# A change to a kernel

A Trainium2 kernel in raw Bass. Each change is traced through the code before it is run; then its result is given, and at the end why.

## The inputs

From the reference program:

~~~python
D_MODEL = 1024
BATCH = 1
SEQ = 256
DEPTH = 2
GRID_W = 64
CTX_LEN = 256
FNET_GROUPS = 4
FNET_GROUP_DIM = 128
FNET_WIDTH = FNET_GROUPS * FNET_GROUP_DIM
NA_HEADS = 8
NA_HEAD_DIM = 64
NA_WIDTH = NA_HEADS * NA_HEAD_DIM
NA_KH = 8
NA_KW = 16
NA_SCALE = NA_HEAD_DIM ** -0.5
MLA_HEADS = 8
MLA_Q_LORA = 256
MLA_KV_LORA = 128
MLA_NOPE_DIM = 64
MLA_ROPE_DIM = 32
MLA_V_DIM = 64
MLA_WIDTH = MLA_HEADS * MLA_V_DIM
MLA_SCALE = (MLA_NOPE_DIM + MLA_ROPE_DIM) ** -0.5
ATTN_BLOCK = 128
ROPE_BASE = 10000.0
N_BRANCH = 3
BRANCH_DIM = 512
FFN_HIDDEN = -(-8 * D_MODEL // (3 * 256)) * 256
NORM_EPS = 1e-5
DEEPNORM_ALPHA = (2 * DEPTH) ** 0.25
DEEPNORM_BETA = (8 * DEPTH) ** -0.25
IN_SIZES = (FNET_WIDTH, NA_WIDTH, NA_WIDTH, NA_WIDTH, MLA_Q_LORA, MLA_KV_LORA, MLA_ROPE_DIM, N_BRANCH * D_MODEL)
IN_DIM = int(sum(IN_SIZES))
IN_OFFSETS = [int(v) for v in np.cumsum(IN_SIZES)[:-1]]
N_MIXERS = 2
N_LAYERS_A = (DEPTH + N_MIXERS - 1) // N_MIXERS
LRU_WIDTH = D_MODEL
def setup_inputs(seed=0):
    out = dict(first_inputs(seed))
    for name, value in second_inputs(seed + 1).items():
        if name != "x":
            out[name + "_2"] = value
    return out
def setup_inputs(seed=0):
    import zlib
    import numpy as np
    out = dict(_drawn_inputs(seed))
    spreads = {}
    factors = {'c_ctx': 3.597,
     'b_mod': 3.173,
     'mla_q_norm_g': 8.0,
     'mla_kv_norm_g': 8.0,
     'w_qr': 4.685,
     'na_rpb': 8.0,
     'norm_mix_g_2': 3.459,
     'lru_b_y_2': 8.0,
     'lru_b_in_2': 6.433,
     'lru_conv_b_2': 5.9,
     'lru_b_a_2': 8.0,
     'lru_b_x_2': 8.0,
     'lru_b_out_2': 22.759,
     'norm_ffn_g_2': 3.703,
     'pool_scale_2': 4.201}
    for name, (base, spread) in spreads.items():
        noise = np.random.default_rng([zlib.crc32(name.encode()), seed]).standard_normal(out[name].shape)
        drawn = base * np.exp(spread * noise) if base else spread * noise
        out[name] = jnp.asarray(drawn.astype(out[name].dtype))
    for name, factor in factors.items():
        out[name] = (out[name] * factor).astype(out[name].dtype)
    return out
~~~

## The kernel

This version passes the check below. Parts that the changes do not touch are left out, as marked.

~~~python
from contextlib import ExitStack
import numpy as np
import concourse.bass as bass
from concourse import mybir
F32 = mybir.dt.float32
F32R = mybir.dt.float32r
ALU = mybir.AluOpType
ACT = mybir.ActivationFunctionType
AX = mybir.AxisListType
P = 128
D = 1024
KT = D // P
SEQ = 256
CTX = 256
TOK = SEQ + CTX
GRID_W = 64
# ... lines 17 to 22 left out
ALPHA = 4 ** 0.25
FFN = 2816
FFN2 = 4096
RPB_RUN = 5 * 31 + GRID_W
C_ID, C_COS, C_SIN, C_WIN, C_ROT, C_SEL = 0, 128, 384, 640, 704, 736
# ... lines 28 to 50 left out
    for half in range(2):
# ... lines 52 to 56 left out
    col = np.arange(P) % GRID_W
# ... lines 58 to 71 left out
    for half in range(2):
        rows = slice(half * P, half * P + P)
        at = C_DFT + 256 + half * SEQ
# ... lines 75 to 89 left out
        self.count = {n: 0 for n in own}
        self.turn, self.stride = None, {}
        self.bank = {}
    def s(self, name):
        return self.start[name]
    def value(self, name, value):
        if self.turn is not None and self.stride.get(name):
            assert value > 0, (name, value)
            return self.turn * self.stride[name] + value
        assert value > 0 or self.dry, (name, value)
        return value
    def at(self, name, further=0):
        return self.value(name, self.start[name] + further)
    def own(self, name):
        return self.value(name, self.count[name])
    def up(self, name, by=1):
        assert name in self.names, name
        self.count[name] += by
        return self.sems[name]
# ... lines 109 to 117 left out
def build(nc, A, out, const):
# ... lines 119 to 129 left out
    X = sb("X", [P, KT, TOK])
    AH = sb("AH", [P, KT, TOK], F32R)
    AL = sb("AL", [P, KT, TOK], F32R)
    SH = sb("SH", [P, 4, KT, P], F32R)
    SL = sb("SL", [P, 4, KT, P], F32R)
    RAW = [sb(f"RAW{p}", [P, KT, 2 * P]) for p in range(2)]
    SIDE = sb("SIDE", [P, KT, 512])
    YH = sb("YH", [P, 4, TOK], F32R)
    YL = sb("YL", [P, 4, TOK], F32R)
    MACC = sb("MACC", [P, KT, TOK])
    VEC = sb("VEC", [P, 4, P])
    MODT = sb("MODT", [P, 4, 48, 3])
    CC = sb("CC", [P, KT, 32])
    CON = sb("CON", [P, C_KEEP])
    ONES = sb("ONES", [P, P])
    MODROW = sb("MODROW", [P, 512])
    DER = sb("DER", [P, 12, KT])
    SM = sb("SM", [P, 16])
    REG = offset[0]
    def reg(name, at, shape, dt=F32):
        return sb(name, shape, dt, at=REG + 4 * at)
    FT = reg("FT", 0, [P, 4, TOK])
    U = reg("U", 2048, [P, 2, 4, 256])
    DFT = reg("DFT", 4096, [P, 1280])
# ... lines 154 to 157 left out
    RPB = reg("RPB", 10240, [P, HEADS, RPB_RUN])
# ... lines 159 to 163 left out
    CQ = reg("CQ", 11264, [P, 2, TOK])
# ... lines 165 to 167 left out
    PR = reg("PR", 10240, [P, 2, TOK])
    PTS = reg("PTS", 11264, [P, 2, 4, 256])
    GATE = reg("GATE", 11264, [P, 4, TOK])
# ... lines 171 to 182 left out
    XIN = nc.alloc_sbuf_tensor_at("XIN", [P, 4, D], F32, offset=16512 + 16384 * 5 + 16384 * 3)
    VROWS = reg("VROWS", 8192, [P, 4, P])
# ... lines 185 to 198 left out
    sem = {n: stack.enter_context(nc.semaphore(n)) for names in OWN.values() for n in names}
    Y8H, Y8L = (y[:, :, :].rearrange("p a b -> p (a b)").rearrange("p (k n) -> p k n", k=KT) for y in (YH, YL))
    IDENT = CON[:, C_ID:C_ID + P]
# ... lines 202 to 223 left out
    class Side:
        def __init__(self, mat, chunk, per_turn=0):
            self.mat, self.chunk, self.per_turn = mat, chunk, per_turn
        def at(self, K):
            return self.chunk if not self.per_turn or K.turn is None else K.turn * self.per_turn + self.chunk
# ... lines 229 to 237 left out
        def pe_rows(self, e, K, j):
            e.wait_ge(sem["side_loaded"], K.at("side_loaded", 16 * (j + 1)))
            if K.s("side_added") + j:
                e.wait_ge(sem["side_added"], K.at("side_added", j))
            for b in (4, 5):
                reader, count = K.bank[b]
                e.wait_ge(sem[reader], K.value(reader, count))
            for k in range(KT):
                g = k % 4
                ins = e.matmul(PS[4][32 * g:32 * g + 32, :], CC[:, k, :], SIDE[:, k, :], start=k < 4, stop=k >= 4)
            ins.then_inc(K.up("side_rows"), 1)
        def act(self, e, K, j):
            e.wait_ge(sem["side_rows"], K.at("side_rows", j + 1))
            e.activation(MODROW[:, :], PS[4][:, :], ACT.Copy).then_inc(K.up("side_row_copied"), 1)
        def pe_turn(self, e, K, j):
            e.wait_ge(sem["side_row_copied"], K.at("side_row_copied", j + 1))
            for q in range(4):
                ins = e.matmul(PS[5][:, 3 * q:3 * q + 3], MODROW[:, q * P:(q + 1) * P], CON[:, C_SEL:C_SEL + 3],
                               start=True, stop=True)
            ins.then_inc(K.up("side_turned"), 1)
            for b in (4, 5):
                K.bank[b] = ("side_added", K.s("side_added") + j + 1)
        def dve(self, e, K, j):
            e.wait_ge(sem["side_turned"], K.at("side_turned", j + 1))
            c = self.at(K)
            name, first = bmod[self.mat]
# ... lines 264 to 266 left out
            bias = VEC[:, t, bass.ds(4 * c + (r + first), 4)] if dyn else VEC[:, t, r + first + 4 * c:r + first + 4 * c + 4]
            ps = PS[5][:, 0:12].rearrange("p (q v) -> p q v", v=3)
# ... lines 269 to 280 left out
        def act(self, e, K):
            for j, s in enumerate(self.sides):
                s.act(e, K, j)
# ... lines 284 to 288 left out
    class Unit:
        kt = KT
        func = ACT.Copy
        offs = (0, P, 0, P)
        read = "aaaa"
        rhs = (AH, AL)
        tokens = (0, TOK)
        nxt = None
        ready = None
# ... lines 298 to 304 stand in the diff
            self.tokens = tokens or self.tokens
            self.offs = offs or self.offs
            self.rhs = rhs or self.rhs
# ... lines 308 to 313 stand in the diff
            return self.tokens
        def sp(self, e, K):
            for p in range(2):
                if K.s("products"):
                    e.wait_ge(sem["weight_low"], K.at("weight_low", 2 * p - 6))
                e.dma_start(RAW[p][:, 0:self.kt, :], self.src(K, p)).then_inc(K.up(f"pair{p}_loaded", 16), 16)
            if self.side:
                self.side.sp(e, K, 0)
        def split_act(self, e, K, m, ahead):
            p = m // 2
            e.wait_ge(sem[f"pair{p}_loaded"], K.at(f"pair{p}_loaded", (32 if ahead else 16)))
            kt, o = self.kt, self.offs[m]
            e.activation(SH[:, m, 0:kt, :], RAW[p][:, 0:kt, o:o + P], ACT.Copy).then_inc(K.up("weight_high"), 1)
        def split_dve(self, e, K, m, ahead):
            p = m // 2
            e.wait_ge(sem["weight_high"], K.at("weight_high", m + 1))
# ... lines 330 to 355 stand in the diff
                    fa += 1
                    K.bank[m] = ("act_read", fa)
                else:
                    fd += 1
                    K.bank[m] = ("dve_read", fd)
        def moving(self, m, k, c0, c1):
            return self.rhs[0][:, k, c0:c1], self.rhs[1][:, k, c0:c1]
        def freed(self, m):
# ... lines 364 to 374 stand in the diff
                if self.nxt:
# ... lines 376 to 382 stand in the diff
        def read_act(self, e, K, m):
            pass
        def read_dve(self, e, K, m):
            pass
    class First(SideOnly):
        def __init__(self, unit):
            self.unit = unit
# ... lines 390 to 392 left out
        def act(self, e, K):
            for m in range(4):
                self.unit.split_act(e, K, m, False)
# ... lines 396 to 404 left out
    class Copied(Columns):
        read = "aaaa"
        def read_act(self, e, K, m):
            c0, c1 = self.wide(m)
            e.activation(self.dst(m), PS[m][:, 0:c1 - c0], self.func, scale=self.scale).then_inc(K.up("act_read"), 1)
# ... lines 410 to 417 left out
    class Values(Columns):
        read = "aaaa"
        hold = True
        def pe(self, e, K):
            for m in range(4):
                e.wait_ge(sem["weight_low"], K.at("weight_low", m - 3))
            for t in range(4):
                reader, count = K.bank[t]
                e.wait_ge(sem[reader], K.value(reader, count))
                for k in range(KT):
                    xh, xl = (a[:, k, t * P:(t + 1) * P] for a in (AH, AL))
                    e.matmul(PS[t][:, :], xh, SH[:, :, k, :], start=k == 0, stop=False)
                    e.matmul(PS[t][:, :], xh, SL[:, :, k, :], start=False, stop=False)
                    ins = e.matmul(PS[t][:, :], xl, SH[:, :, k, :], start=False, stop=k == KT - 1)
                ins.then_inc(K.up("products"), 1)
# ... lines 433 to 438 left out
    class Branch(Columns):
        kt = 4
        read = "dddd"
        rhs = (YH, YL)
        def read_dve(self, e, K, m):
            c0, c1 = self.tokens
            i = self.half * 4 + m
            acc, gate, ps = MACC[:, i, c0:c1], GATE[:, m, c0:c1], PS[m][:, 0:c1 - c0]
            e.wait_ge(sem["act_read"], K.at("act_read", -4 + m + 1))
            if self.b == 0:
                e.tensor_tensor(acc, ps, gate, ALU.mult).then_inc(K.up("dve_read"), 1)
                return
            tmp = HT[:, m % 2, c0:c1]
            e.tensor_tensor(tmp, ps, gate, ALU.mult).then_inc(K.up("dve_read"), 1)
            e.wait_ge(sem["dve_read"], K.own("dve_read"))
            e.tensor_tensor(acc, acc, tmp, ALU.add).then_inc(K.up("dve_done"), 1)
            e.wait_ge(sem["dve_done"], K.own("dve_done"))
            if self.b == 2:
                e.tensor_copy(HH[:, i, c0:c1], acc).then_inc(K.up("dve_done"), 1)
                e.wait_ge(sem["dve_done"], K.own("dve_done"))
                e.tensor_tensor(HL[:, i, c0:c1], acc, HH[:, i, c0:c1].bitcast(F32), ALU.subtract) \
                    .then_inc(K.up("hidden_low"), 1)
    def stats_pool(e, K, first, tiles, c0, c1, mean, ready):
        for n, k in enumerate(tiles):
            e.wait_ge(sem[ready], K.at(ready, n + 1))
            z = X[:, k, c0:c1]
            if first and n == 0:
                if mean:
                    e.tensor_copy(S1[:, c0:c1], z).then_inc(K.up("pool_done"), 1)
                e.tensor_tensor(S2[:, c0:c1], z, z, ALU.mult).then_inc(K.up("pool_done"), 1)
                e.wait_ge(sem["pool_done"], K.own("pool_done"))
            else:
                if mean:
                    e.tensor_tensor(S1[:, c0:c1], S1[:, c0:c1], z, ALU.add).then_inc(K.up("pool_done"), 1)
                e.tensor_tensor(SQ[:, c0:c1], z, z, ALU.mult).then_inc(K.up("pool_done"), 1)
                e.wait_ge(sem["pool_done"], K.own("pool_done"))
                e.tensor_tensor(S2[:, c0:c1], S2[:, c0:c1], SQ[:, c0:c1], ALU.add).then_inc(K.up("pool_done"), 1)
                e.wait_ge(sem["pool_done"], K.own("pool_done"))
    class Residual(Columns):
        read = "dddd"
        stats = True
        def read_dve(self, e, K, m):
            i = self.tile0 + m
            c0, c1 = self.tokens
            if self.bias:
                tmp = HT[:, m % 2, 0:SEQ]
                e.tensor_scalar(tmp, PS[m][:, 0:SEQ], vec(self.bias, i), self.scale(0, i), ALU.add, ALU.mult) \
                    .then_inc(K.up("dve_done"), 1)
                e.wait_ge(sem["dve_done"], K.own("dve_done"))
                e.tensor_tensor(X[:, i, 0:SEQ], X[:, i, 0:SEQ], tmp, ALU.add).then_inc(K.up("dve_read"), 1)
                return
            for s, c in enumerate(range(c0, c1, SEQ)):
                ins = e.scalar_tensor_tensor(out=X[:, i, c:c + SEQ], in0=PS[m][:, c:c + SEQ], scalar=self.scale(s, i),
                                             in1=X[:, i, c:c + SEQ], op0=ALU.mult, op1=ALU.add)
                ins.then_inc(K.up("dve_read" if c + SEQ == c1 else "dve_done"), 1)
        def dve(self, e, K):
            if self.prep:
                self.prep(e, K)
            super().dve(e, K)
        def pool(self, e, K):
            if self.stats:
                c0, c1 = self.tokens
                stats_pool(e, K, self.first, range(self.tile0, self.tile0 + 4), c0, c1, self.mean,
                           "dve_read")
    class UpGated(Columns):
        read = "aadd"
        def src(self, K, p):
            w = rows(A["w_ffn_gate" if p == 0 else "w_ffn_up"][self.layer])
            if self.per_turn and K.turn is not None:
                return w[:, :, bass.ds(K.turn * self.per_turn + self.col, 256)]
            return w[:, :, self.col:self.col + 256]
        def read_act(self, e, K, m):
            if m < 2:
                c0, c1 = self.tokens
                e.wait_ge(sem["dve_read"], K.at("dve_read", m - 1))
                e.activation(SG[:, m, c0:c1], PS[m][:, 0:c1 - c0], ACT.Silu).then_inc(K.up("act_read"), 1)
        def read_dve(self, e, K, m):
            if m < 2:
                return
            c0, c1 = self.tokens
            j = m - 2
            h = self.h0 + j
            e.wait_ge(sem["act_read"], K.at("act_read", j + 1))
            e.tensor_tensor(HT[:, j, c0:c1], PS[m][:, 0:c1 - c0], SG[:, j, c0:c1], ALU.mult).then_inc(K.up("dve_read"), 1)
            e.wait_ge(sem["dve_read"], K.own("dve_read"))
            e.tensor_copy(HH[:, h, c0:c1], HT[:, j, c0:c1]).then_inc(K.up("dve_done"), 1)
            e.wait_ge(sem["dve_done"], K.own("dve_done"))
            e.tensor_tensor(HL[:, h, c0:c1], HT[:, j, c0:c1], HH[:, h, c0:c1].bitcast(F32), ALU.subtract) \
                .then_inc(K.up("hidden_low"), 1)
            e.wait_ge(sem["hidden_low"], K.own("hidden_low"))
    class UpSquared(Columns):
        read = "dddd"
        tokens = (0, SEQ)
        def read_act(self, e, K, m):
            e.activation(SG4[:, m, :], PS[m][:, 0:SEQ], ACT.Relu).then_inc(K.up("act_read"), 1)
        def read_dve(self, e, K, m):
            h = self.h0 + m
            e.wait_ge(sem["act_read"], K.at("act_read", m + 1))
            ht = HT4[:, m, :]
            e.scalar_tensor_tensor(out=ht, in0=PS[m][:, 0:SEQ], scalar=0.0, in1=SG4[:, m, :], op0=ALU.max,
                                   op1=ALU.mult).then_inc(K.up("dve_read"), 1)
            e.wait_ge(sem["dve_read"], K.own("dve_read"))
            e.tensor_copy(HH[:, h, 0:SEQ], ht).then_inc(K.up("dve_done"), 1)
            e.wait_ge(sem["dve_done"], K.own("dve_done"))
            e.tensor_tensor(HL[:, h, 0:SEQ], ht, HH[:, h, 0:SEQ].bitcast(F32), ALU.subtract).then_inc(K.up("hidden_low"), 1)
    SG4 = SG[:, :, :].rearrange("p a b -> p (a b)").rearrange("p (m n) -> p m n", n=SEQ)
    HT4 = HT[:, :, :].rearrange("p a b -> p (a b)").rearrange("p (m n) -> p m n", n=SEQ)
# ... lines 546 to 552 stand in the diff
                return w[:, bass.ds(K.turn * self.per_turn + self.krow, self.kt), c:c + 256]
            return w[:, self.krow:self.krow + self.kt, c:c + 256]
    class Norm:
        def __init__(self, tokens=(0, TOK), mean=True, write_x=True, to="a", eps=LN_EPS, stats=False, prep=None,
                     g=None, b=None, sc=None, sh=None):
            self.tokens, self.mean, self.write_x, self.to, self.eps = tokens, mean, write_x, to, eps
            self.stats = stats
            self.prep, self.g, self.b, self.sc, self.sh = prep, g, b, sc, sh
        def sp(self, e, K):
            pass
        def pe(self, e, K):
            c0, c1 = self.tokens
            e.wait_ge(sem["pool_done"], K.at("pool_done"))
            for b in (4, 5):
                reader, count = K.bank[b]
                e.wait_ge(sem[reader], K.value(reader, count))
# ... lines 569 to 573 left out
        def dve(self, e, K):
# ... lines 575 to 581 left out
                e.tensor_scalar(MU[:, c0:c1], PS[4][:, 0:n], 1.0 / D, None, ALU.mult).then_inc(K.up("dve_done"), 1)
                e.wait_ge(sem["dve_done"], K.own("dve_done"))
                e.tensor_tensor(var, MU[:, c0:c1], MU[:, c0:c1], ALU.mult).then_inc(K.up("dve_done"), 1)
                e.wait_ge(sem["dve_done"], K.own("dve_done"))
                e.scalar_tensor_tensor(out=var, in0=PS[5][:, 0:n], scalar=1.0 / D, in1=var, op0=ALU.mult,
                                       op1=ALU.subtract).then_inc(K.up("dve_done"), 1)
                e.wait_ge(sem["dve_done"], K.own("dve_done"))
# ... lines 589 to 593 left out
            e.wait_ge(sem["dve_done"], K.own("dve_done"))
# ... lines 595 to 600 left out
                    e.tensor_tensor(t, X[:, k, c0:c1], MU[:, c0:c1], ALU.subtract).then_inc(K.up("dve_done"), 1)
                    e.wait_ge(sem["dve_done"], K.own("dve_done"))
# ... lines 603 to 606 left out
            for k in range(KT):
                if k + 1 < KT:
                    centre(k + 1)
                if self.to == "a":
                    e.wait_ge(sem["modulated"], K.at("modulated", k + 1))
                    a = A32[:, k % 2, c0:c1]
                    e.tensor_copy(AH[:, k, c0:c1], a).then_inc(K.up("dve_done"), 1)
                    e.wait_ge(sem["dve_done"], K.own("dve_done"))
                    e.tensor_tensor(AL[:, k, c0:c1], a, AH[:, k, c0:c1].bitcast(F32), ALU.subtract) \
                        .then_inc(K.up("input_low"), 1)
        def act(self, e, K):
# ... lines 618 to 620 left out
            for k in range(KT):
# ... lines 622 to 626 left out
                if self.to == "a":
                    if k >= 2:
                        e.wait_ge(sem["input_low"], K.at("input_low", k - 1))
# ... lines 630 to 633 left out
                    for s, c in enumerate(range(c0, c1, SEQ)):
                        last = c + SEQ == c1
                        at = c - c0
                        e.activation(A32[:, k % 2, c:c + SEQ], src[:, at:at + SEQ], ACT.Identity,
                                     bias=self.sh(s, k), scale=self.sc(s, k)) \
                            .then_inc(K.up("modulated" if last else "act_done"), 1)
# ... lines 640 to 653 left out
    class LoadTransform(Load):
        def act(self, e, K):
            e.wait_ge(sem["input_low"], K.at("input_low"))
            if K.s("products"):
                e.wait_ge(sem["products"], K.at("products"))
                e.wait_ge(sem["hidden_low"], K.at("hidden_low"))
            e.dma_start(DFT[:, :], const[:, C_DFT:C_DFT + 1280]).then_inc(K.up("constants_loaded", 16), 16)
    class LoadRpb(Load):
        def __init__(self, layer):
            self.layer = layer
        def act(self, e, K):
            e.wait_ge(sem["dve_read"], K.at("dve_read"))
            e.wait_ge(sem["products"], K.at("products"))
            flat = A["na_rpb"].rearrange("l h a b -> (l h a b)")
            for r in range(2):
                first = flat.offset + self.layer * 3720 + 464 - (10 - r) * 31 - 15 - 63
                src = bass.AP(flat.tensor, first, [[1, GRID_W], [465, HEADS], [1, RPB_RUN]])
                e.dma_start(RPB[64 * r:64 * r + 64, :, :], src).then_inc(K.up("rpb_loaded", 16), 16)
    class LoadLatentWeights(Load):
        def __init__(self, layer):
            self.layer = layer
        def act(self, e, K):
            e.wait_ge(sem["side_rows"], K.at("side_rows"))
            w_uq, w_qr = (A[n][self.layer].rearrange("(k p) (h c) -> p k h c", p=P, h=HEADS) for n in ("w_uq", "w_qr"))
            for k in range(2):
                e.dma_start(W96[:, k, :, 0:64], w_uq[:, k]).then_inc(K.up("latent_w_loaded", 16), 16)
                e.dma_start(W96[:, k, :, 64:96], w_qr[:, k]).then_inc(K.up("latent_w_loaded", 16), 16)
            e.dma_start(WUK, A["w_uk"][self.layer]).then_inc(K.up("latent_w_loaded", 16), 16)
            e.dma_start(WUV, A["w_uv"][self.layer]).then_inc(K.up("latent_w_loaded", 16), 16)
    class LoadWindows(Load):
        def act(self, e, K):
            e.wait_ge(sem["dve_read"], K.at("dve_read"))
            e.wait_ge(sem["products"], K.at("products"))
            e.wait_ge(sem["hidden_low"], K.at("hidden_low"))
            src = const[:, C_POOL:C_ALL].rearrange("p (g n) -> p g n", g=4)
            e.dma_start(PINV[:, :, :], src).then_inc(K.up("constants_loaded", 16), 16)
    class Fourier:
# ... lines 691 to 695 left out
        def pe(self, e, K):
            e.wait_ge(sem["act_read"], K.at("act_read"))
            e.wait_ge(sem["constants_loaded"], K.at("constants_loaded"))
            for b in (4, 5, 6, 7):
                reader, count = K.bank[b]
                e.wait_ge(sem[reader], K.value(reader, count))
            for s in range(self.streams):
                for tt in range(2):
                    for gp in range(2):
# ... lines 705 to 708 left out
                        for g in range(2):
                            ins = e.matmul(PS[4 + b][:, 256 * g:256 * g + 256],
# ... lines 711 to 713 left out
                for gp in range(2):
                    e.wait_ge(sem["features_copied"], K.at("features_copied", 4 * s + 4))
                    for g in range(2):
                        for tt in range(2):
# ... lines 718 to 720 left out
                            ins = e.matmul(y, u[:, P:2 * P], DFT[:, 768 + tt * SEQ:768 + (tt + 1) * SEQ],
# ... lines 722 to 727 left out
        def act(self, e, K):
            for s in range(self.streams):
                for tt in range(2):
                    for gp in range(2):
                        n = 4 * s + 2 * tt + gp
                        e.wait_ge(sem["features_done"], K.at("features_done", n + 1))
                        if s:
                            e.wait_ge(sem["tokens_done"], K.at("tokens_done", 2 * s))
                        e.activation(U[:, tt, 2 * gp:2 * gp + 2, :], PS[4 + 2 * tt + gp][:, :].rearrange(
                      "p (g n) -> p g n", g=2), ACT.Copy).then_inc(K.up("features_copied"), 1)
                for gp in range(2):
                    e.wait_ge(sem["tokens_done"], K.at("tokens_done", 2 * s + gp + 1))
                    e.activation(YH[:, 2 * gp:2 * gp + 2, s * SEQ:(s + 1) * SEQ],
                                 PS[4 + gp][:, :].rearrange("p (g n) -> p g n", g=2), ACT.Copy) \
                        .then_inc(K.up("branch_high"), 1)
# ... lines 743 to 761 left out
    class Attention:
# ... lines 763 to 777 left out
        def pe(self, e, K):
            V = NV if self.kind == "na" else MV
# ... lines 780 to 874 left out
                    e.wait_ge(sem["dve_done"], K.own("dve_done"))
# ... lines 876 to 882 left out
                e.wait_ge(sem["dve_done"], K.own("dve_done"))
# ... lines 884 to 947 left out
        def act(self, e, K):
            nq = self.nq
            e.wait_ge(sem["act_read"], K.own("act_read"))
            for t in range(2):
                e.activation(SQ3[:, t, 0:nq], CQ[:, t, 0:nq], ACT.Square).then_inc(K.up("act_done"), 1)
            e.activation(SQ3[:, 2, :], CKV[:, :], ACT.Square).then_inc(K.up("act_done"), 1)
            e.wait_ge(sem["var_done"], K.at("var_done", 1))
            e.activation(RT[:, 0, 0:nq], RT[:, 0, 0:nq], ACT.Sqrt).then_inc(K.up("root_done"), 1)
            e.activation(RT[:, 1, :], RT[:, 1, :], ACT.Sqrt).then_inc(K.up("root_done"), 1)
            for h in range(HEADS):
                e.wait_ge(sem["qkv_done"], K.at("qkv_done", 2 * h + 1))
                e.activation(Q96[0:96, h, 0:nq], PS[4 + 2 * (h % 2)][0:96, 0:nq], ACT.Copy, scale=MLA_SCALE) \
                    .then_inc(K.up("queries_copied"), 1)
            for t in range(4):
                e.wait_ge(sem["qkv_done"], K.at("qkv_done", 17 + t))
                if t == 0:
                    e.wait_ge(sem["squares_summed"], K.at("squares_summed", 1))
                    e.wait_ge(sem["latent_normed"], K.at("latent_normed", 3))
                e.activation(MV[:, t, :], PS[4 + 2 * (t % 2)][:, :], ACT.Copy).then_inc(K.up("queries_copied"), 1)
# ... lines 967 to 974 left out
            e.tensor_tensor(SM_ROPE[64:96, 0, :], PS[6][64:96, 0:SEQ], SIN, ALU.mult).then_inc(K.up("dve_done"), 1)
            e.wait_ge(sem["dve_done"], K.own("dve_done"))
            e.tensor_tensor(KR[64:96, 0:SEQ], KR[64:96, 0:SEQ], COS, ALU.mult).then_inc(K.up("dve_done"), 1)
            e.wait_ge(sem["dve_done"], K.own("dve_done"))
            e.tensor_tensor(KR[64:96, 0:SEQ], KR[64:96, 0:SEQ], SM_ROPE[64:96, 0, :], ALU.add) \
                .then_inc(K.up("dve_done"), 1)
            e.wait_ge(sem["dve_done"], K.own("dve_done"))
# ... lines 982 to 986 left out
            e.wait_ge(sem["dve_done"], K.own("dve_done"))
# ... lines 988 to 1003 left out
                e.wait_ge(sem["dve_done"], K.own("dve_done"))
                e.tensor_tensor(q, q, cos, ALU.mult).then_inc(K.up("dve_done"), 1)
                e.wait_ge(sem["dve_done"], K.own("dve_done"))
# ... lines 1007 to 1012 left out
        def act(self, e, K):
            e.dma_start(CON[:, :], const[:, 0:C_KEEP]).then_inc(K.up("constants_loaded", 16), 16)
            e.wait_ge(sem["dve_done"], K.at("dve_done", 1))
            for name, n in VECTORS:
                t, r = place[name]
                src = A[name].rearrange(DIMS[len(A[name].shape)]).rearrange("(n p) -> n p", p=P)
                e.dma_start(VROWS[r:r + n, t, :], src).then_inc(K.up("constants_loaded", 16), 16)
            e.dma_start(XIN[:, 0:2, :], A["x"][0].rearrange("(t p) d -> p t d", p=P)).then_inc(K.up("tokens_loaded", 16), 16)
            e.dma_start(XIN[:, 2:4, :], A["ctx"][0].rearrange("(t p) d -> p t d", p=P)) \
                .then_inc(K.up("tokens_loaded", 16), 16)
            e.wait_ge(sem["copied_out"], K.at("copied_out", 1))
            e.wait_ge(sem["dve_done"], K.at("dve_done", 4))
            for v, name in enumerate(("c", "c_ctx", "c_2")):
                e.activation(CC[:, :, v], vec(name, 0, 8), ACT.Silu).then_inc(K.up("silu_done"), 1)
        def dve(self, e, K):
            e.memset(VROWS[:, :, :], 0.0).then_inc(K.up("dve_done"), 1)
            e.wait_ge(sem["dve_done"], K.own("dve_done"))
# ... lines 1030 to 1061 left out
        def act(self, e, K):
            e.wait_ge(sem["lambda_done"], K.at("lambda_done"))
            e.wait_ge(sem["act_read"], K.own("act_read"))
            for k in range(KT):
                e.activation(LT[:, k, :], LA[:, k, :], ACT.Tanh, scale=DER[:, 7, k:k + 1]).then_inc(K.up("act_done"), 1)
            e.wait_ge(sem["act_done"], K.own("act_done"))
            for k in range(KT):
                e.activation(LA[:, k, :], LA[:, k, :], ACT.Exp, scale=DER[:, 6, k:k + 1]).then_inc(K.up("decay_done"), 1)
            e.wait_ge(sem["one_minus_a2"], K.at("one_minus_a2", 1))
            e.activation(LT[:, :, :], LT[:, :, :], ACT.Sqrt).then_inc(K.up("decay_done"), 1)
        def dve(self, e, K):
            e.wait_ge(sem["act_read"], K.at("act_read"))
            e.tensor_tensor(GI[:, :, :], GI[:, :, :], XC[:, :, :], ALU.mult).then_inc(K.up("dve_done"), 1)
            e.wait_ge(sem["dve_done"], K.own("dve_done"))
            e.wait_ge(sem["decay_done"], K.at("decay_done", KT))
            e.tensor_tensor(XC[:, :, :], LA[:, :, :], LA[:, :, :], ALU.mult).then_inc(K.up("dve_done"), 1)
            e.wait_ge(sem["dve_done"], K.own("dve_done"))
# ... lines 1079 to 1082 left out
            e.tensor_tensor(GI[:, :, :], GI[:, :, :], LT[:, :, :], ALU.mult).then_inc(K.up("dve_done"), 1)
            e.wait_ge(sem["dve_done"], K.own("dve_done"))
# ... lines 1085 to 1087 left out
            e.wait_ge(sem["dve_done"], K.own("dve_done"))
            e.tensor_tensor(XC[:, :, :], XC[:, :, :], GB[:, :, :], ALU.mult).then_inc(K.up("dve_done"), 1)
            e.wait_ge(sem["dve_done"], K.own("dve_done"))
            e.tensor_copy(AH[:, :, 0:SEQ], XC[:, :, :]).then_inc(K.up("dve_done"), 1)
            e.wait_ge(sem["dve_done"], K.own("dve_done"))
# ... lines 1093 to 1104 left out
                e.wait_ge(sem["dve_done"], K.own("dve_done"))
# ... lines 1106 to 1109 left out
            e.wait_ge(sem["dve_done"], K.own("dve_done"))
# ... lines 1111 to 1113 left out
                e.wait_ge(sem["dve_done"], K.own("dve_done"))
            e.tensor_copy(Y8H[:, i, :], xc).then_inc(K.up("dve_done"), 1)
            e.wait_ge(sem["dve_done"], K.own("dve_done"))
            e.tensor_tensor(Y8L[:, i, :], xc, Y8H[:, i, :].bitcast(F32), ALU.subtract).then_inc(K.up("hidden_low"), 1)
    class Blocks(Columns):
        kt = 2
        tokens = (0, SEQ)
        ready = ("hidden_low", False)
        def src(self, K, p):
            return rows(self.w[2 * self.u + p])
        def moving(self, m, k, c0, c1):
            i = 2 * (2 * self.u + m // 2) + k
            return Y8H[:, i, :], Y8L[:, i, :]
# ... lines 1127 to 1134 left out
    class Pooling:
# ... lines 1136 to 1138 left out
        def dve(self, e, K):
            e.memset(PS1[:, :, 0:16], 0.0).then_inc(K.up("dve_done"), 1)
            e.wait_ge(sem["dve_done"], K.own("dve_done"))
            e.memset(PS2[:, :, 0:16], 0.0).then_inc(K.up("dve_done"), 1)
            e.wait_ge(sem["dve_done"], K.own("dve_done"))
            e.wait_ge(sem["x_normed"], K.at("x_normed"))
            e.wait_ge(sem["constants_loaded"], K.at("constants_loaded"))
            last = 16 + SEQ
            src = None
            for g in range(4):
# ... lines 1149 to 1151 left out
                if g == 0:
                    e.tensor_copy(PS2[:, :, 16:last], PA[:, :, :]).then_inc(K.up("dve_done"), 1)
                    e.wait_ge(sem["dve_done"], K.own("dve_done"))
# ... lines 1155 to 1157 left out
                e.wait_ge(sem["dve_done"], K.own("dve_done"))
# ... lines 1159 to 1161 left out
                e.wait_ge(sem["dve_done"], K.own("dve_done"))
                e.tensor_tensor(PA[:, lo:lo + 2, :], o[:, lo:lo + 2, 16:last], PA[:, lo:lo + 2, :],
                                ALU.subtract).then_inc(K.up("dve_done"), 1)
                e.wait_ge(sem["dve_done"], K.own("dve_done"))
                e.tensor_copy(Y8H[:, lo:lo + 2, :], PA[:, lo:lo + 2, :]).then_inc(K.up("dve_done"), 1)
                e.wait_ge(sem["dve_done"], K.own("dve_done"))
                e.tensor_tensor(Y8L[:, lo:lo + 2, :], PA[:, lo:lo + 2, :], Y8H[:, lo:lo + 2, :].bitcast(F32),
                                ALU.subtract).then_inc(K.up("hidden_low"), 1)
                e.wait_ge(sem["hidden_low"], K.own("hidden_low"))
    class Finish:
        def pool(self, e, K):
            pass
        def pe(self, e, K):
            for b in range(4):
                reader, count = K.bank[b]
                e.wait_ge(sem[reader], K.value(reader, count))
            e.wait_ge(sem["x_normed"], K.at("x_normed"))
            for t in range(2):
                for half in range(2):
                    for j in range(4):
                        ins = e.transpose(PS[2 * t + half][:, j * P:(j + 1) * P],
                                          OUTT[:, 4 * half + j, t * P:(t + 1) * P], IDENT)
                    ins.then_inc(K.up("x_turned"), 1)
# ... lines 1185 to 1188 left out
        def act(self, e, K):
            for n in range(1, 4, 2):
                e.wait_ge(sem["x_turned"], K.at("x_turned", n + 1))
                e.activation(OUTS[:, n // 2, 512:1024], PS[n][:, :], ACT.Copy).then_inc(K.up("act_done"), 1)
# ... lines 1193 to 1199 left out
    class LruConst:
# ... lines 1201 to 1203 left out
        def dve(self, e, K):
            lam = vec("lru_lambda_2", 0, 8)
            w, z, y, q, m = (DER[:, j, :] for j in (8, 9, 10, 11, 5))
            def st(ins):
                ins.then_inc(K.up("dve_done"), 1)
                e.wait_ge(sem["dve_done"], K.own("dve_done"))
# ... lines 1210 to 1226 left out
        def act(self, e, K):
            e.wait_ge(sem["lambda_done"], K.at("lambda_done", 1))
            e.activation(DER[:, 8, :], DER[:, 8, :], ACT.Exp, scale=-1.0).then_inc(K.up("silu_done"), 1)
    def prep_ln(gname, bname, row, alpha, mat, chunk_sc, streams):
        def f(e, K):
            e.tensor_scalar(DER[:, 0, :], vec(gname, row, 8), alpha, None, ALU.mult).then_inc(K.up("dve_done"), 1)
            e.tensor_scalar(DER[:, 1, :], vec(bname, row, 8), alpha, None, ALU.mult).then_inc(K.up("dve_done"), 1)
# ... lines 1234 to 1243 left out
                e.tensor_scalar(DER[:, 4 + s, :], mod(mat, chunk, s), 1.0, None, ALU.add).then_inc(K.up("dve_done"), 1)
                e.wait_ge(sem["dve_done"], K.own("dve_done"))
# ... lines 1246 to 1251 left out
            e.wait_ge(sem["dve_done"], K.own("dve_done"))
# ... lines 1253 to 1255 left out
        e.tensor_tensor(DER[:, 3, :], mod(3, 2, 2), vec("pool_scale_2", 0, 8), ALU.mult).then_inc(K.up("dve_done"), 1)
        e.wait_ge(sem["dve_done"], K.own("dve_done"))
    seq = []
    wi = [A["w_in"][l] for l in range(2)]
    def sides(layer):
        return iter(SIDES[layer])
    SIDES = {
# ... lines 1263 to 1270 stand in the diff
    start = Start()
    seq.append(start)
    seq.append(SideOnly(Side(0, 0)))
    seq.append(("loop", 3, [SideOnly(Side(0, 1, 1))]))
    for l in range(2):
        N = TOK if l == 0 else SEQ
        streams = N // SEQ
        tok = (0, N)
        it = sides(l)
        if l == 0:
            seq.append(Norm(tokens=tok, g=lambda k: DER[:, 0, k:k + 1], b=lambda k: DER[:, 1, k:k + 1],
# ... lines 1282 to 1288 stand in the diff
        seq.append(Fourier(streams))
        def merge(b):
            for half in range(2):
                g0 = 2464 + b * D + half * 512
                seq.append(Copied(w=wi[l], cols=(g0, g0 + 256), tokens=tok, side=next_side(it), func=ACT.Sigmoid,
                                  dst=lambda m, N=N: GATE[:, m, 0:N]))
                seq.append(Branch(w=A["w_branch"][l][b], cols=(half * 512, half * 512 + 256), tokens=tok, b=b,
                                  half=half, ready=("branch_low", False)))
        merge(0)
        seq.append(Copied(w=wi[l], cols=(512, 768), tokens=tok, side=next_side(it), scale=NA_SCALE,
                          dst=lambda m, N=N: NQ[:, m, 0:N]))
        seq.append(Copied(w=wi[l], cols=(1024, 1280), side=next_side(it), dst=lambda m: NK[:, m, :]))
        seq.append(LoadRpb(l))
        seq.append(Values(w=wi[l], cols=(1536, 1792), side=next_side(it)))
# ... lines 1303 to 1307 left out
        seq.append(LoadLatentWeights(l))
        seq.append(small)
        seq.append(Latent(l, N))
        seq.append(Attention("mla", streams))
        merge(2)
        for half in range(2):
            seq.append(Residual(w=A["w_out"][l], cols=(half * 512, half * 512 + 256), tokens=tok, rhs=(HH, HL),
                                ready=("hidden_low", False), side=next_side(it), tile0=4 * half, first=half == 0,
                                scale=lambda s, i: DER[:, 4 + s, i:i + 1], prep=prep_gain(l, 2, streams) if half == 0 else None))
        seq.append(Norm(tokens=tok, g=lambda k: DER[:, 0, k:k + 1], b=lambda k: DER[:, 1, k:k + 1],
                        sc=lambda s, k: DER[:, 2 + s, k:k + 1], sh=lambda s, k, l=l: mod(l, 3, s, k),
                        prep=prep_ln("ln1_g", "ln1_b", 8 * l, ALPHA, l, 4, streams)))
# ... lines 1320 to 1338 stand in the diff
                        to=None if final else "a", stats=final,
                        prep=prep_ln("ln2_g", "ln2_b", 8 * l, 1.0 if final else ALPHA, None if final else 1, 1, 2)))
    lat = (0, SEQ)
    def rms(gname, row, mat, chunk, **kw):
        return Norm(tokens=lat, mean=False, write_x=False, eps=RMS_EPS, sc=lambda s, k: DER[:, 2, k:k + 1],
# ... lines 1344 to 1362 stand in the diff
    seq.append(LruConst())
    seq.append(Lru())
    seq += [Residual(w=A["lru_w_out_2"][0], cols=(half * 512, half * 512 + 256), tokens=lat, tile0=4 * half,
                     first=half == 0, mean=False, bias="lru_b_out_2", ready=("input_low", True),
                     scale=lambda s, i: mod(2, 2, 2, i)) for half in range(2)]
    seq.append(rms("norm_ffn_g_2", 0, 2, 3))
    mlp(0)
    seq.append(rms("norm_mix_g_2", 8, 3, 0, to="pool"))
    seq.append(LoadWindows())
    seq.append(Pooling())
    pool_units = [PoolBlocks(w=A["pool_w_2"][0], u=u, tile0=4 * u, first=u == 0, mean=False, prep=prep_pool if u == 0 else None,
# ... lines 1374 to 1377 left out
    seq.append(Norm(tokens=lat, mean=False, write_x=False, eps=RMS_EPS, to="out", g=lambda k: vec("final_norm_g_2", k)))
# ... lines 1379 to 1385 left out
    units = [s for turns, g in groups for s in g if isinstance(s, Unit)]
# ... lines 1387 to 1416 left out
def write_programs(groups, sems, nc, stack):
    starts, strides, banks = count_signals(groups, sems)
    def program(engine, eng):
        K = Counts(eng, sems, OWN[engine])
        for gi, (turns, sections) in enumerate(groups):
# ... lines 1422 to 1426 left out
            elif any(stride[n] for n in K.names):
                if engine == "pe":
                    for b, (reader, v) in sorted(banks[gi].items()):
                        if v > begin[reader]:
                            before, count = K.bank[b]
                            eng.wait_ge(sems[before], count)
# ... lines 1433 to 1476 left out
~~~

## The check

Each version is built for the chip and then run in the instruction-level simulator with its race detector on. The run must end, and the outputs must be finite and agree with the reference within bounds. A version can fail by a data race, a semaphore race, a deadlock, NaN or inf, wrong values, a read of memory that it has not written, or a refusal by the build. The simulator fills memory that was never written with NaN and refuses most reads of bytes that still belong to an earlier tile.

## Change 1, to the kernel above

~~~diff
--- before.py
+++ after.py
@@ -298,7 +298,8 @@
         hold = False
         def __init__(self, w=None, cols=None, tokens=None, offs=None, rhs=None, rhs_count=KT, side=None, ready=None,
                      dst=None, func=None, scale=1.0, layer=0, col=0, h0=0, krow=0, kt=None, per_turn=0, tile0=0, b=0,
-                     half=0, u=0, first=True, stats=None, mean=True, bias=None, prep=None):
+                     half=0, u=0, first=True, stats=None, mean=True, bias=None, prep=None,
+                     by_k=False, late=0):
             self.w, self.cols, self.rhs_count, self.side, self.dst, self.scale = w, cols, rhs_count, side, dst, scale
             self.layer, self.col, self.h0, self.krow, self.per_turn, self.tile0 = layer, col, h0, krow, per_turn, tile0
             self.b, self.half, self.u, self.first, self.mean, self.bias, self.prep = b, half, u, first, mean, bias, prep
@@ -308,6 +309,7 @@
             self.ready = ready or self.ready
             self.func = func or self.func
             self.kt = kt or self.kt
+            self.by_k, self.late = by_k, late
             if stats is not None:
                 self.stats = stats
         def wide(self, m):
@@ -330,26 +332,42 @@
             kt, o = self.kt, self.offs[m]
             e.tensor_tensor(SL[:, m, 0:kt, :], RAW[p][:, 0:kt, o:o + P], SH[:, m, 0:kt, :].bitcast(F32),
                             ALU.subtract).then_inc(K.up("weight_low"), 1)
+        def order(self):
+            first = 4 if self.by_k else 2 if self.late else 0
+            early = 0 if self.by_k else self.kt - self.late
+            steps = [(m, k) for m in range(first) for k in range(early)]
+            if self.by_k:
+                steps += [(m, k) for k in range(early, self.kt) for m in range(first)]
+            else:
+                steps += [(m, k) for m in range(first) for k in range(early, self.kt)]
+            return steps + [(m, k) for m in range(first, 4) for k in range(self.kt)]
         def pe(self, e, K):
-            for m in range(4):
-                if m == 1 and self.side:
+            waited = -1
+            if self.side and self.by_k:
+                self.side.pe_rows(e, K, 0)
+            for m, k in self.order():
+                if self.side and (m, k) == (1, 0) and not self.by_k:
                     self.side.pe_rows(e, K, 0)
-                if m == 2 and self.side:
+                if self.side and (m, k) == (3, 0) and not self.by_k:
                     self.side.pe_turn(e, K, 0)
-                e.wait_ge(sem["weight_low"], K.at("weight_low", m - 3))
-                reader, count = K.bank[m]
-                e.wait_ge(sem[reader], K.value(reader, count))
                 c0, c1 = self.wide(m)
                 ps = PS[m][:, 0:c1 - c0]
-                for k in range(self.kt):
-                    xh, xl = self.moving(m, k, c0, c1)
-                    if m == 0 and self.ready:
-                        producer, per_k = self.ready
-                        e.wait_ge(sem[producer], K.at(producer, k + 1 - self.rhs_count if per_k else 0))
-                    e.matmul(ps, SH[:, m, k, :], xh, start=k == 0, stop=False)
-                    e.matmul(ps, SH[:, m, k, :], xl, start=False, stop=False)
-                    ins = e.matmul(ps, SL[:, m, k, :], xh, start=False, stop=k == self.kt - 1)
-                ins.then_inc(K.up("products"), 1)
+                xh, xl = self.moving(m, k, c0, c1)
+                if k == 0:
+                    e.wait_ge(sem["weight_low"], K.at("weight_low", m - 3))
+                    reader, count = K.bank[m]
+                    e.wait_ge(sem[reader], K.value(reader, count))
+                if k > waited and self.ready:
+                    producer, per_k = self.ready
+                    e.wait_ge(sem[producer], K.at(producer, k + 1 - self.rhs_count if per_k else 0))
+                    waited = k
+                e.matmul(ps, SH[:, m, k, :], xh, start=k == 0, stop=False)
+                e.matmul(ps, SH[:, m, k, :], xl, start=False, stop=False)
+                ins = e.matmul(ps, SL[:, m, k, :], xh, start=False, stop=k == self.kt - 1)
+                if k == self.kt - 1:
+                    ins.then_inc(K.up("products"), 1)
+            if self.side and self.by_k:
+                self.side.pe_turn(e, K, 0)
             fa, fd = K.s("act_read"), K.s("dve_read")
             for m in range(4):
                 if self.read[m] == "a":
@@ -364,11 +382,13 @@
             return 4 if self.hold else m + 1
         def act(self, e, K):
             for m in range(4):
+                if self.side and not self.hold and m == (0 if self.by_k else 1):
+                    self.side.act(e, K, 0)
                 e.wait_ge(sem["products"], K.at("products", self.freed(m)))
                 if self.nxt:
                     self.nxt.split_act(e, K, m, True)
                 self.read_act(e, K, m)
-                if m == 1 and self.side:
+                if m == 3 and self.side and self.hold:
                     self.side.act(e, K, 0)
         def dve(self, e, K):
             for m in range(4):
@@ -376,7 +396,7 @@
                     self.nxt.split_dve(e, K, m, True)
                 e.wait_ge(sem["products"], K.at("products", m + 1))
                 self.read_dve(e, K, m)
-                if m == 2 and self.side:
+                if m == 3 and self.side:
                     self.side.dve(e, K, 0)
         def pool(self, e, K):
             pass
@@ -546,7 +566,7 @@
     class Down(Residual):
         rhs = (HH, HL)
         stats = False
-        ready = ("hidden_low", False)
+        ready = ("hidden_low", True)
         def src(self, K, p):
             w, c = rows(self.w), self.cols[p]
             if self.per_turn and K.turn is not None:
@@ -1263,8 +1283,8 @@
         0: [(0, c) for c in range(4, 12)] + [(2, c) for c in range(4)],
         1: [(2, c) for c in range(9, 12)] + [(3, c) for c in range(9)],
     }
-    def up_gated(l, tokens, col, h0, per, side):
-        return UpGated(layer=l, tokens=tokens, col=col, h0=h0, per_turn=per, side=side, ready=("input_low", True))
+    def up_gated(l, tokens, col, h0, per, side, by_k=False):
+        return UpGated(by_k=by_k, layer=l, tokens=tokens, col=col, h0=h0, per_turn=per, side=side, ready=("input_low", True))
     def next_side(it):
         s = next(it, None)
         return Side(*s) if s else None
@@ -1282,7 +1302,7 @@
                             sc=lambda s, k: DER[:, 2 + s, k:k + 1], sh=lambda s, k: mod(0, 0, s, k),
                             prep=prep_ln("ln_in_g", "ln_in_b", 0, ALPHA, 0, 1, 2)))
         seq.append(LoadTransform())
-        seq.append(Copied(w=wi[l], cols=(0, 256), tokens=tok, side=next_side(it), ready=("input_low", True),
+        seq.append(Copied(w=wi[l], cols=(0, 256), tokens=tok, side=next_side(it), ready=("input_low", True), by_k=True,
                           dst=lambda m, N=N: FT[:, m, 0:N]))
         if l == 0:
             first_unit = seq[-1]
@@ -1320,19 +1340,16 @@
         assert next(it, None) is None, "a modulation chunk has no place"
         def down(krow, kt, half, per, side, last):
             return Down(w=A["w_ffn_down"][l], cols=(half * 512, half * 512 + 256), tokens=tok, krow=krow, kt=kt,
-                        rhs_count=kt, per_turn=per, side=side, tile0=4 * half, first=half == 0, stats=last,
+                        rhs_count=kt, per_turn=per, side=side, tile0=4 * half, first=half == 0, stats=last, late=0 if half else 2,
                         scale=lambda s, i: DER[:, 4 + s, i:i + 1],
                         prep=prep_gain(l, 5, streams) if half == 0 else None)
-        body = [up_gated(l, tok, 256 * u, 2 * u, 1024, None) for u in range(4)]
-        body += [down(0, 8, half, 8, None, False) for half in range(2)]
-        if l == 0:
-            for u in range(6):
-                body[u].side = Side(1, u, 6)
+        hosted = [(2, c) for c in range(4, 9)] if l == 0 else [(3, 9), (3, 10), (3, 11)]
+        hosted = [Side(*c) for c in hosted] + [None] * (5 - len(hosted))
+        seq += [up_gated(l, tok, 2048 + 256 * u, 2 * u, 0, hosted[u], by_k=u == 0) for u in range(3)]
+        seq += [down(16, 6, half, 0, hosted[3 + half], False) for half in range(2)]
+        body = [up_gated(l, tok, 256 * u, 2 * u, 1024, Side(1, u, 6) if l == 0 else None) for u in range(4)]
+        body += [down(0, 8, half, 8, Side(1, 4 + half, 6) if l == 0 else None, True) for half in range(2)]
         seq.append(("loop", 2, body))
-        last = [(2, c) for c in range(4, 9)] if l == 0 else [(3, 9), (3, 10), (3, 11)]
-        tail_sides = [Side(*c) for c in last] + [None] * (5 - len(last))
-        seq += [up_gated(l, tok, 2048 + 256 * u, 2 * u, 0, tail_sides[u]) for u in range(3)]
-        seq += [down(16, 6, half, 0, tail_sides[3 + half], True) for half in range(2)]
         final = l == 1
         seq.append(Norm(tokens=tok, g=lambda k: DER[:, 0, k:k + 1], b=lambda k: DER[:, 1, k:k + 1],
                         sc=lambda s, k: DER[:, 2 + s, k:k + 1], sh=lambda s, k: mod(1, 0, s, k),
@@ -1344,19 +1361,20 @@
                     sh=lambda s, k: mod(mat, chunk, 2, k), prep=prep_rms(gname, row, mat, chunk + 1), **kw)
     def mlp(layer):
         w1, w2 = A["ffn_w1_2"][layer], A["ffn_w2_2"][layer]
-        def part(base, per, last):
-            units = [UpSquared(w=w1, cols=(base * P + 512 * u, base * P + 512 * u + 256), per_turn=per * P, h0=4 * u,
+        def part(base, per, first):
+            units = [UpSquared(by_k=first and u == 0, w=w1, cols=(base * P + 512 * u, base * P + 512 * u + 256), per_turn=per * P, h0=4 * u,
                                ready=("input_low", True)) for u in range(2)]
             units += [Down(w=w2, cols=(half * 512, half * 512 + 256), tokens=lat, krow=base, kt=8, per_turn=per,
-                           tile0=4 * half, first=half == 0, stats=last, mean=False,
+                           tile0=4 * half, first=half == 0, stats=not first, mean=False, rhs_count=8,
+                           late=0 if half else 4,
                            scale=lambda s, i: mod(2 + layer, 5, 2, i)) for half in range(2)]
             return units
-        seq.append(("loop", 3, part(0, 8, False)))
-        seq.extend(part(24, 0, True))
+        seq.extend(part(0, 0, True))
+        seq.append(("loop", 3, part(8, 8, False)))
     seq.append(rms("norm_mix_g_2", 0, 2, 0))
     for half in range(2):
         seq.append(Gelu(w=A["lru_w_y_2"][0], cols=(half * 512, half * 512 + 256), tokens=lat, ready=("input_low", True),
-                        tile0=4 * half))
+                        tile0=4 * half, by_k=half == 0))
     seq += [Conv(w=A["lru_w_in_2"][0], cols=(half * 512, half * 512 + 256), tokens=lat, tile0=4 * half) for half in range(2)]
     seq += [GateBlocks(w=A["lru_w_a_2"][0], u=u, dst=LA, bias="lru_b_a_2") for u in range(2)]
     seq += [GateBlocks(w=A["lru_w_x_2"][0], u=u, dst=GI, bias="lru_b_x_2") for u in range(2)]
~~~

### Trace

1. Hunks in the diff's order.
- `__init__` gains `by_k`, `late`.
- `order()` and `Unit.pe` iterate (m, k) pairs over PS[0..3]. Side work (PS[4], PS[5]) moves: rows at (1,0) or first, turn at (3,0) or last.
- `Unit.act` moves `side.act` before the products wait of m = 1 (0 with `by_k`), or after m = 3 with `hold`.
- `Unit.dve` moves `side.dve` to m = 3.
- `Down.ready` becomes per k on `hidden_low`.
- `up_gated`, the first `Copied`, `UpSquared` and `Gelu` gain `by_k`.
- The FFN of each layer runs its tail (16, 6) first, then the two-turn loop. `stats=True` moves to the Downs in the loop.
- `mlp` runs one part first, then a three-turn loop with stats.

2. `order()`. With `by_k` and kt = 8, first = 4 and early = 0: (0,0),(1,0),(2,0),(3,0),(0,1)…(3,7). With `late=2`, kt = 6: (0,0..3),(1,0..3),(0,4),(0,5),(1,4),(1,5), then m = 2 and 3. With `late=4`, kt = 8: four, four, the rest of both, then 2 and 3. Each pair occurs once, and k = 0 comes first for each m.

3. Do interleaved groups clear each other's written bits? The Trainium skill's PSUM page says that a start clears one bank over the written quadrants. Group m owns bank PS[m], so four open groups sit in four banks. `start=k == 0` clears only its own. `products` rises at k = 7 in the order m = 0, 1, 2, 3, as the readers count.

4. Are the operand waits kept? `k > waited` waits once per new k. For `input_low` the values are s-7 at k = 0, s-4 at k = 3 and s at k = 7. Weight and bank waits stand at k = 0 of each m. In the late order (1,0..3) follow waits already made by m = 0. No operand loses its wait.

5. `Down.ready` per k. Three UpGated units raise `hidden_low` six times in the order h = 0..5, and `rhs_count=kt` = 6: k = 0 waits s-5, k = 5 waits s. In the loop four units give eight, kt = 8. UpSquared gives 2·4 = 8, with `rhs_count=8`. The increments follow the HL writes, and the HH writes precede them with a wait. The counts match.

6. Can the side work deadlock? In a plain unit the PE issues rows before (1,0). ACT passes products 1 and then waits `side_rows` before products 2. The PE waits `side_row_copied` only at (3,0). With `late`, product 1 comes after (0,kt-1), with the rows already issued. With `by_k` the rows come first, `side.act` comes before any products wait, and the turn comes last. DVE waits `side_turned` after m = 3's read, and no earlier PE wait of that unit needs it. `Values` waits products 4 anyway and its side calls on the PE are left out. No cycle appears in the printed lines.

7. Modulation chunks. `Side(1, u, 6)` for u = 0..5 in two turns gives 0..5 and 6..11, so all twelve chunks. The next Norm uses `mod(1, 0)` and `mod(1, 1)`, which are chunks 0..3 from turn 0. (2, 4..8) and (3, 9..11) now run earlier, each once.

8. HH reuse with the tail first. The tail Downs read HH[0..5]. DVE writes HH[0] in loop turn 0 only after `products` of the new UpGated. The Trainium skill's TensorE page says matmuls complete in program order, so the Down products are complete by then.

9. The accumulated sum. X receives k-tiles 16..21, then 0..7 and 8..15. The total is the same up to rounding. Columns 2048..2815 feed rows 16..21 of the tail, and columns 0..2047 feed the loop. In `mlp`, base 0 goes first and the loop covers 8, 16 and 24.

10. Stats inside the loop: is the result right? `first=half == 0` restarts S1 and S2 on each turn, so the last turn's sums are the sums of the final X if each read sees the proper X.

11. Who orders Pool's reads against the next turn's writes of X? Pool in turn 0, half 0, runs for tile 0: `e.wait_ge(sem[ready], K.at(ready, n + 1))`, then `e.tensor_copy(S1[:, c0:c1], z)` and `e.tensor_tensor(S2[:, c0:c1], z, z, ALU.mult)` with `z = X[:, k, c0:c1]`. In turn 1 DVE runs `scalar_tensor_tensor(out=X[:, i, c:c + SEQ], ...)` on the same tile 0. The wait on `dve_read` orders turn 0's write before Pool's read, in that direction only.

12. Looking for the reverse direction. Before turn 1's write DVE waits `weight_high` in `split_dve`, `products`, `side_turned` in the side work, and in UpGated `act_read`, `dve_read`, `dve_done` and `hidden_low`. The PE waits `weight_low`, bank readers (`act_read`, `dve_read`, `side_added`), `hidden_low`, `input_low` and the side semaphores. ACT waits `pair_loaded`, `products`, `dve_read` and `side_rows`. SP waits `weight_low` in the printed lines; its side lines are left out. None is raised by Pool. `pool_done` is awaited by Pool itself and by `Norm.pe`, which stands after the loop. The printed part of `prep_gain` shows no such wait either; much of it is left out.

13. Does the loop edge order them? `value` returns `self.turn * self.stride[name] + value`, so the semaphores keep counting across turns and no reset shows. The printed entry code gives only the PE waits on bank readers. Lines 1433 to 1476 are left out, so a barrier cannot be excluded, but nothing printed needs one. Distance in time is long (four UpGated units), yet that is no ordering. In the old code, of the Downs only the tail ones ran stats, directly before the Norm whose `pool_done` wait closed this. The move into the loop strips the closing line. The same holds for `mlp`, with three turns and Pool reading `X[:, k, 0:256]`.

14. Remaining place: `nxt`. A loop's last unit now splits ahead for either its own first unit or the unit after the loop. After `mlp(0)` that may be PoolBlocks with a different `kt`, and a final loop has no later unit at all. The lines assigning `nxt` are left out, so this is a secondary doubt, and later in the run.

15. Weighing. Reordered accumulation, per-k waits and side moves hold. The unordered pair is Pool's read of X tile 0 in turn 0 of layer 0's loop against DVE's write of it in turn 1. It is missing on every schedule as printed, and is met before anything in `mlp`. The forecast is a data race on X.

Verdict before the run: it fails with a data race (chance of passing: 17 in 100).

### Result

The version failed with a data race.

~~~text
RaceCondition: Single-core race (core 0)
WRITE(X_49) without proper synchronization with prior op READ(X_49) which is Pool instruction #53, but this WRITE is only synchronized with Pool instructions through #51.
Prior Instruction I-18963 :  PL TensorTensor out=[dt.float32@S2_93_set:[[512, 128], [1, 512]]] in=[dt.float32@X_49_set:[[4096, 128], [1, 512]], dt.float32@X_49_set:[[4096, 128], [1, 512]]] op=AluOpType.mult  update:S[pool_done]++1
Current Instruction I-5278 : DVE TensorScalarPtr wait:S[products]>=R[DVE_tmp_5192] out=[dt.float32@X_49_set:[[4096, 128], [1, 256]]] in=[dt.float32@ps0_set:[[512, 128], [1, 256]], dt.float32@DER_66_set+32:[[96, 128], [1, 1]], dt.float32@X_49_set:[[4096, 128], [1, 256]]] op0=AluOpType.mult reverse0=False op1=AluOpType.add reverse1=False apply_transpose=False is_tensor_scalar_addr=False is_scalar_tensor_tensor=True is_tensor_tensor_scan=False negate_second_output=False  update:S[dve_done]++1
~~~

## Trying a fix

Steps 11 to 13 found it: Pool #53 is turn 0's `S2` product over X tile 0, and the DVE write is turn 1's; DVE knows Pool only through #51. Before tile 0, DVE needs the `pool_done` count at the section's start, which covers all the previous turn's statistics.

~~~diff
--- before.py
+++ after.py
@@ -501,4 +501,6 @@
             i = self.tile0 + m
             c0, c1 = self.tokens
+            if self.stats and self.first and m == 0:
+                e.wait_ge(sem["pool_done"], K.at("pool_done"))
             if self.bias:
                 tmp = HT[:, m % 2, 0:SEQ]
~~~

`K.at("pool_done")` grows by a turn's stride, so one wait in half 0 covers the previous turn's reads of all eight tiles, in both the FFN and the `mlp` loops. Pool's older work needs only earlier counts, so no cycle arises. The doubt is step 14: a loop's last Down must split weights for its own first unit, yet `PoolBlocks` or nothing follows the `mlp` loops. That may show as wrong values or a deadlock. Chance of passing: 57 in 100.

The patched version failed with a data race.

~~~text
RaceCondition: Single-core race (core 0)
WRITE(RAW0_54) without proper synchronization with prior op WRITE(RAW0_54) that updates pair0_loaded to 1728, but this WRITE only waited on pair0_loaded >= 1712. Both are SDMA packets (numbered per (queue, engine) ring, over the whole run, in the order their producers registered them): prior is packets on HWDGE queue of SP (qSPDynamicHW) engines 0,1,2,3,4,5,6,7,8,9,10,11,12,13,14,15 (#262 on engine 0); current is packets on HWDGE queue of SP (qSPDynamicHW) engines 0,1,2,3,4,5,6,7,8,9,10,11,12,13,14,15 (#264 on engine 0): same ring (engine 0), but no packet from #262 up to (not including) #264  [cut]
[cut]
~~~

### A second try, on top of the first

The X race is gone; a fault it hid shows. `pair0_loaded` rises 16 per unit, so 1728 is load 108. Counting units, with likely five in the left-out lines, makes that the last Down of turn 0 in `mlp(1)`'s loop, and the write is turn 1's first load. With no unit after, that Down's `nxt` is likely None: a turn splits 12 tiles, not 16. With W splits at turn 0's entry, turn 1 waits W+12-6 = W+6, which covers only load 107 (1712); W+10 is needed. The change put the loop last. Likewise `mlp(0)`'s loop likely prepares `PoolBlocks` weights, kt 2, for its own kt 8. Each loop needs a like unit behind it: a straight last part supplies one and keeps the straight `by_k` first part. Layer loops precede `Copied` or `Gelu`.

~~~diff
--- before.py
+++ after.py
@@ -1364,14 +1364,15 @@
     def mlp(layer):
         w1, w2 = A["ffn_w1_2"][layer], A["ffn_w2_2"][layer]
-        def part(base, per, first):
+        def part(base, per, first, last):
             units = [UpSquared(by_k=first and u == 0, w=w1, cols=(base * P + 512 * u, base * P + 512 * u + 256), per_turn=per * P, h0=4 * u,
                                ready=("input_low", True)) for u in range(2)]
             units += [Down(w=w2, cols=(half * 512, half * 512 + 256), tokens=lat, krow=base, kt=8, per_turn=per,
-                           tile0=4 * half, first=half == 0, stats=not first, mean=False, rhs_count=8,
+                           tile0=4 * half, first=half == 0, stats=last, mean=False, rhs_count=8,
                            late=0 if half else 4,
                            scale=lambda s, i: mod(2 + layer, 5, 2, i)) for half in range(2)]
             return units
-        seq.extend(part(0, 0, True))
-        seq.append(("loop", 3, part(8, 8, False)))
+        seq.extend(part(0, 0, True, False))
+        seq.append(("loop", 2, part(8, 8, False, False)))
+        seq.extend(part(24, 0, False, True))
     seq.append(rms("norm_mix_g_2", 0, 2, 0))
     for half in range(2):
~~~

Bases 0, then 8 and 16 in two turns, then 24 cover all 32 row tiles once. The loop's last Down now splits for an UpSquared of kt 8 on either exit, so a turn gives 16 splits and the load wait reaches W+10. Statistics of the final X come from the last part. The layer loops still need the first repair. Left over are a wrong guess about `nxt` and values that no completed run has yet compared. Chance of passing: 86 in 100.

The patched version passed the check.

The run confirms both hunks together, not each alone, and not on a chip. Both faults are cured. Given up: `mlp` no longer ends on its loop, which takes two turns instead of three, and DVE holds tile 0 until Pool has read all eight tiles. Outside loops the wait adds order likely not needed. The second cause guessed at left-out lines: "likely five" holds per layer, and the count also takes `PoolBlocks` as two units. That the last Down's `nxt` is None stays inferred from the two numbers in the message, since the lines that set it are left out. `mlp(0)`'s wrong weights were never shown by a run.

## Why change 1 failed

The deciding rule for X is in the Trainium skill's overview: engines run unsynchronized, and unsynced access to one memory is a real hazard. Before the change, stats sat in the tail Downs, followed by the Norm whose PE waits `pool_done`.

On a chip a late Pool would sum an already updated X in a turn that is not the last. By the printed code the next turn restarts S1 and S2 (`first and n == 0`) after its own wait on `dve_read`, so those sums are discarded and the final statistics would not change; not run. The check refuses the unordered pair all the same.

The second fault has its own rule: a wait in a loop counts on the stride of a whole turn, so each turn must split as many weight tiles as it uses. The last unit has to prepare the first unit of the next turn. Before the change the tail behind the `mlp` loop gave it a unit of the same `kt`.

The trace in hindsight. Steps 11 to 13 decided the first fault. Step 13 left open a barrier in left-out lines; the result shows that none orders this pair. Step 12 rested partly on the left-out part of `prep_gain`, which likewise gives no such edge. The mlp race named in step 13 was never reached without the wait. With the wait, by the count of loads, the run passed all of `mlp(0)`'s loop with its stats; the patched version keeps stats out of those loops. Step 14's doubt about `nxt`, ranked secondary, fits the second fault: the final loop with no later unit. Its other half, `PoolBlocks` after `mlp(0)`, was mended without a run that tested it. The patched version still ends each layer's FFN on a loop and passes.

To carry over. When statistics or any other cross-engine read moves from straight code into a loop body, check that the next turn's writer waits for that reader, itself or through another engine that has waited; a wait standing only after the loop does not order it. When the section behind a loop changes or goes away, check also what the loop's last unit prepares for the next turn.
